# A change to a kernel

A Trainium2 kernel in raw Bass. Each change is traced through the code before it is run; then its result is given, and at the end why.

## The inputs

From the reference program:

~~~python
D_MODEL = 1024
BATCH = 1
SEQ = 256
DEPTH = 2
DEC_BATCH = 8
DEC_SEQ = 1
PAST_LEN = 2048
PAGE_SIZE = 128
HD_A = 64
H_A = D_MODEL // HD_A
D_A = H_A * HD_A
W_LORA = 64
A_LORA = 64
G_LORA = 128
A_COLS = 3 * D_A + W_LORA + A_LORA + G_LORA
RWKV_GN_EPS = 6.4e-4
HD_B = 128
H_B = D_MODEL // HD_B
D_B = H_B * HD_B
CONV_W = 4
GDN_CHUNK = 64
B_COLS = 4 * D_B + 2 * H_B
IN_COLS = A_COLS + B_COLS + 2 * D_MODEL
D_FF = 2816
N_SUB = 3
FFN_RES = 0.5
RMS_EPS = 1e-6
kernel_name = 'hybrid_rwkv7_gdn_macaron_decoder_step'
_drawn_inputs = setup_inputs
def setup_inputs(seed: int = 0) -> dict:
    key = jax.random.key(seed)
    ks = jax.random.split(key, 40)
    f32 = jnp.float32
    def nrm(k, shape, s):
        return jax.random.normal(k, shape, f32) * s
    def uni(k, shape, lo, hi):
        return jax.random.uniform(k, shape, f32, minval=lo, maxval=hi)
    return {
        'x_prompt': nrm(ks[0], (BATCH, SEQ, D_MODEL), 1.0),
        'x_sample': nrm(ks[1], (DEC_BATCH, DEC_SEQ, D_MODEL), 1.0),
        'c_prompt': nrm(ks[2], (BATCH, D_MODEL), 1.0),
        'c_sample': nrm(ks[3], (DEC_BATCH, D_MODEL), 1.0),
        'state_rwkv_shift': nrm(ks[4], (DEPTH, DEC_BATCH, A_COLS), 1.0),
        'state_rwkv_wkv': nrm(ks[5], (DEPTH, DEC_BATCH, H_A, HD_A, HD_A), 0.1),
        'state_gdn_conv': nrm(ks[6], (DEPTH, DEC_BATCH, CONV_W - 1, 3 * D_B), 0.5),
        'state_gdn_ssm': nrm(ks[7], (DEPTH, DEC_BATCH, H_B, HD_B, HD_B), 0.05),
        'w_ada': nrm(ks[8], (DEPTH, D_MODEL, 3 * N_SUB * D_MODEL), 0.5 * D_MODEL ** -0.5),
        'b_ada': nrm(ks[9], (DEPTH, 3 * N_SUB * D_MODEL), 0.02),
        'norm_pre': 1.0 + nrm(ks[10], (DEPTH, N_SUB, D_MODEL), 0.1),
        'norm_post': 1.0 + nrm(ks[11], (DEPTH, N_SUB, D_MODEL), 0.1),
        'ffn_up': nrm(ks[12], (DEPTH, 2, D_MODEL, 2 * D_FF), D_MODEL ** -0.5),
        'ffn_down': nrm(ks[13], (DEPTH, 2, D_FF, D_MODEL), D_FF ** -0.5),
        'w_in': nrm(ks[14], (DEPTH, D_MODEL, IN_COLS), D_MODEL ** -0.5),
        'w_out': nrm(ks[15], (DEPTH, D_MODEL, D_MODEL), D_MODEL ** -0.5),
        'rwkv_mu': uni(ks[16], (DEPTH, A_COLS), 0.0, 1.0),
        'rwkv_w0': uni(ks[17], (DEPTH, D_A), -6.0, -1.0),
        'rwkv_w2': nrm(ks[18], (DEPTH, W_LORA, D_A), 0.5 * W_LORA ** -0.5),
        'rwkv_a0': nrm(ks[19], (DEPTH, D_A), 0.1),
        'rwkv_a2': nrm(ks[20], (DEPTH, A_LORA, D_A), A_LORA ** -0.5),
        'rwkv_g2': nrm(ks[21], (DEPTH, G_LORA, D_A), G_LORA ** -0.5),
        'rwkv_k_k': 0.85 + nrm(ks[22], (DEPTH, D_A), 0.05),
        'rwkv_k_a': 1.0 + nrm(ks[23], (DEPTH, D_A), 0.05),
        'rwkv_r_k': nrm(ks[24], (DEPTH, H_A, HD_A), 0.1),
        'rwkv_ln_w': 1.0 + nrm(ks[25], (DEPTH, D_A), 0.1),
        'rwkv_ln_b': nrm(ks[26], (DEPTH, D_A), 0.02),
        'gdn_conv': nrm(ks[27], (DEPTH, CONV_W, 3 * D_B), CONV_W ** -0.5),
        'gdn_a_log': jnp.log(uni(ks[28], (DEPTH, H_B), 1.0, 16.0)),
        'gdn_dt_bias': jnp.log(jnp.expm1(uni(ks[29], (DEPTH, H_B), 0.001, 0.1))),
        'gdn_norm_w': 1.0 + nrm(ks[30], (DEPTH, HD_B), 0.1),
    }
def setup_inputs(seed=0):
    import zlib
    import numpy as np
    out = dict(_drawn_inputs(seed))
    spreads = {}
    factors = {'rwkv_ln_b': 8.0}
    for name, (base, spread) in spreads.items():
        noise = np.random.default_rng([zlib.crc32(name.encode()), seed]).standard_normal(out[name].shape)
        drawn = base * np.exp(spread * noise) if base else spread * noise
        out[name] = __import__('jax').numpy.asarray(drawn.astype(out[name].dtype))
    for name, factor in factors.items():
        out[name] = (out[name] * factor).astype(out[name].dtype)
    return out
~~~

## The kernel

This version passes the check below. Parts that the changes do not touch are left out, as marked.

~~~python
import itertools
from contextlib import ExitStack
import concourse.bass as bass
from concourse import mybir
F32, F32R = mybir.dt.float32, mybir.dt.float32r
ALU = mybir.AluOpType
ACT = mybir.ActivationFunctionType
AX_X = mybir.AxisListType.X
P = 128
DEPTH, D = 2, 1024
NT = D // P
NPR, NS = 256, 8
T = NPR + NS
C = 64
NC = NPR // C
NROW = NS + 1
H_A, HD_A = 16, 64
H_B, HD_B = 8, 128
A_COLS = 3 * D + 64 + 64 + 128
A_TILES = A_COLS // P
Q_COLS = 3 * D
Q_TILES = Q_COLS // P
AB_COL = A_COLS + Q_COLS
Z_COL = AB_COL + 2 * H_B
IN_COLS = Z_COL + D + 2 * D
D_FF = 2816
FT = D_FF // P
# ... lines 28 to 34 stand in the diff
TILE = NT * P
HI = 3
DOWN = ((0, 8), (8, 8), (16, 6))
ADA_N = 512
ADA_BLOCKS = 9 * D // ADA_N
ADA_UNITS = 4
ADA_FIRST, ADA_FFN, ADA_MIX, EDGE = 4, 10, 18, 3
UNITS = 16
# ... lines 43 to 48 stand in the diff
Y_BANKS = (4, 1)
B16 = 16
GATHER0, FETCH0, SOLVE0, STORE0 = (18, 30, 66), (19, 31, 67), (20, 32, 68), (22, 34, 69)
CLEAR0, SCATTER0, INV0 = (29, 35, 67), (30, 36, 70), (32, 38, 72)
class Signal:
    def __init__(self, sem, step=1):
        self.sem, self.step = sem, step
        self.reset()
    def reset(self):
        self.posted, self.base, self.taken = 0, 0, {}
    def layer_ends(self):
        self.base, self.taken = self.posted, {}
    def one(self):
        self.posted += 1
        return self.step
    def all(self):
        return self.nth(self.posted)
    def next(self, eng, n=1):
        self.taken[id(eng)] = self.taken.get(id(eng), 0) + n
        return self.at(self.taken[id(eng)])
    def at(self, n):
        return self.nth(self.base + n)
    def nth(self, n):
        assert n > 0
        return self.step * n
# ... lines 74 to 88 left out
def edge_pieces(l, sub):
    return EDGE if (l, sub) in ((0, 0), (0, 1), (0, 2), (1, 0)) else 0
def weight_plan():
# ... lines 92 to 95 left out
    def edge(l, sub):
        if edge_pieces(l, sub):
            edges.append(len(plan))
        plan.extend(units(edge_pieces(l, sub)))
    for l in range(DEPTH):
# ... lines 101 to 120 left out
    slot, before, nth_load = ([0] * len(plan) for _ in range(3))
# ... lines 122 to 136 left out
def build(nc, I, O):
    ctx = ExitStack()
    with ctx:
# ... lines 140 to 163 left out
        xT = sb("xT", NT, T)
# ... lines 165 to 172 left out
        big, big_r = sb_both("big", ZG)
# ... lines 174 to 194 left out
        h_lo = h_r[:, :, :]
# ... lines 196 to 254 left out
        rs = sb("rs", T)
        pcol = sb("pcol", 3 * P)
        ncol = sb("ncol", NT + A_TILES)
        modv = sb("modv", ADA_TILES, NROW)
        mod_a = sb("mod_a", 3 * NT, NROW)
# ... lines 260 to 290 left out
        banks = [ctx.enter_context(nc.psum_tensor(f"bank{n}", [P, 512], F32)) for n in range(8)]
# ... lines 292 to 306 left out
        x_ready = signal("x_ready")
        edge_tr = signal("edge_tr")
# ... lines 309 to 318 left out
        rs_ready = signal("rs_ready")
        scaled = signal("scaled")
        cut_ready = signal("cut_ready")
        h_ready = signal("h_ready")
# ... lines 323 to 329 left out
        st_out = signal("st_out", 16)
# ... lines 331 to 433 left out
        act_chain = signal("act_chain")
        dve_chain = signal("dve_chain")
# ... lines 436 to 438 left out
        def bm(ap, n):
            return ap.unsqueeze(1).to_broadcast([ap.shape[0], n, ap.shape[1]])
# ... lines 441 to 459 left out
        def gather(act, run):
# ... lines 461 to 467 left out
            for rows, cols, part_of in blocks():
                act.dma_start(lt_blocks[part_of, :, :].rearrange("u s t -> s u t"), lt[rows, :, cols]).then_inc(block_in.sem, block_in.one())
# ... lines 470 to 506 left out
        def scatter(act, run):
# ... lines 508 to 510 left out
            for rows, cols, part_of in blocks():
                act.dma_start(into[rows, :, 2 * cols.start:2 * cols.stop], t_blocks[part_of].rearrange("u s t w -> s u (t w)")).then_inc(block_out.sem, block_out.one())
# ... lines 513 to 543 left out
        def settled(act, run):
# ... lines 545 to 547 left out
            act.copy(lt[:, :, 0:32].rearrange("p u (a t) -> p u a t", t=B16), pair_cols(both, 5, 1, 0)).then_inc(inv_c.sem, inv_c.one())
        def invert_dve(dve, run, s):
# ... lines 550 to 552 left out
            if s % 2 == 0:
                by = level[:, n - 4, :].rearrange("p (a t) -> p a t", t=1 << n).unsqueeze(1).to_broadcast([P, UNITS, 32 >> n, 1 << n])
                dve.tensor_tensor(level_cols(x_b, n, 0), level_bank(2, n), by, ALU.mult).then_inc(inv_x.sem, inv_x.one())
# ... lines 556 to 563 left out
            dve.scalar_tensor_tensor(into, level_bank(3, 4), upper[:, n - 4:n - 3], tt_1, ALU.mult, ALU.add).then_inc(inv_t.sem, inv_t.one())
# ... lines 565 to 571 left out
        slot, before, nth_load = ring_slots(plan, in_mixing, edges)
# ... lines 573 to 581 left out
        def loaded(eng, n):
            eng.wait_ge(w_in_slot[slot[n]].sem, w_in_slot[slot[n]].nth(nth_load[n]))
# ... lines 584 to 600 left out
        with nc.Block() as block:
# ... lines 602 to 678 left out
            def _(sp):
# ... lines 680 to 703 left out
                def ends(m):
                    sp.wait_ge(ends_taken.sem, ends_taken.nth(m + 1))
                    for dst, rows, n in ((O["prompt_rwkv_shift"][m].rearrange("b (j f) -> (b j) f", f=P), 26, 0),
# ... lines 707 to 709 left out
                        sp.dma_start(dst, last[0:rows, n, :]).then_inc(side_out.sem, side_out.one())
# ... lines 711 to 716 left out
                for n in sorted(range(len(plan)), key=lambda n: before[n]):
                    if lora_layer < DEPTH and before[n] >= where[(lora_layer, "down0", 3 * NT - 1)]:
                        sp.wait_ge(lin_done.sem, done((lora_layer, "down0", 3 * NT - 1)))
                        for name, rows in (("w2", HALVES[0]), ("a2", HALVES[1])):
                            sp.dma_start(lora_w2a2[rows, :], I["rwkv_" + name][lora_layer]).then_inc(lora_in.sem, lora_in.one())
# ... lines 722 to 726 left out
            for l in range(DEPTH):
                @block.tensor
                def _(pe):
                    def mm(out, lhsT, rhs, start=True, stop=True):
                        return pe.matmul(out, lhsT, rhs, start=start, stop=stop)
                    def weights(key):
                        m, n = split_no[key], where[key]
                        kt, cols = tile_size(*key[1:])
                        pe.wait_ge(lo_ready.sem, lo_ready.nth(m + 1))
                        return (w_hi[:, m % HI, 0:kt * cols].rearrange("p (k n) -> p k n", k=kt),
                                ring_r[:, slot[n], 0:kt * cols].rearrange("p (k n) -> p k n", k=kt))
                    def linear(out, key, x_hi, x_lo, start=True, stop=True):
                        hi, lo = weights((l, *key))
# ... lines 740 to 745 left out
                    def enter(outs, keys, x_hi):
                        both = [weights((l, *key)) for key in keys]
                        for k in range(NT):
                            pe.wait_ge(h_ready.sem, h_ready.next(pe))
# ... lines 750 to 755 left out
                    def ada_piece():
                        b, u = divmod(next(pe_piece), ADA_UNITS + 1)
                        if u == ADA_UNITS:
                            pe.wait_ge(ada_evicted.sem, ada_evicted.nth(b + 1))
# ... lines 760 to 764 left out
                        if u == 0 and b:
                            pe.wait_ge(ada_taken.sem, ada_taken.nth(b))
# ... lines 767 to 792 left out
                    def ffn(i_ffn):
                        for t in range(FT):
# ... lines 795 to 802 left out
                            if i_ffn == 1 and t % 2 and t // 2 < H_B:
                                n = t // 2
                                rows, e = slice(32 * (n % 4), 32 * (n % 4) + NS), n // 4
# ... lines 806 to 829 left out
                    if l == 0:
                        pe.wait_ge(sel_ready.sem, sel_ready.next(pe))
                        pe.wait_ge(pool_done.sem, pool_done.nth(2))
# ... lines 833 to 854 left out
                    def loras(s):
                        if s == 0:
                            pe.wait_ge(lora_x.sem, lora_x.next(pe))
                            pe.wait_ge(lora_in.sem, lora_in.nth(2 * (l + 1)))
# ... lines 859 to 954 left out
                    def samples(s):
# ... lines 956 to 988 left out
                        if s == 12:
                            pe.wait_ge(s_act.sem, s_act.at(3))
                            mm(banks[7][:, 64:128], ones_half[:, :], rs[:, 0:64]).then_inc(s_pe.sem, s_pe.one())
# ... lines 992 to 1011 left out
                    def group_norm(j, s):
# ... lines 1013 to 1020 left out
                        if s == 1:
                            pe.wait_ge(gn_sq.sem, gn_sq.at(j + 1))
                            mm(out[:, NPR:2 * NPR], ones_half[:, :], gn_square).then_inc(gn_sum.sem, gn_sum.one())
                            if j == 0:
                                pe.wait_ge(g2_in.sem, g2_in.nth(3 + l))
# ... lines 1026 to 1109 left out
                    if l == 0:
                        pe.wait_ge(ada_taken.sem, ada_taken.nth(ADA_MIX + ADA_FFN - 4))
                    else:
                        pe.wait_ge(ada_taken.sem, ada_taken.nth(len(ada)))
# ... lines 1114 to 1130 left out
                    def sample_rows():
                        pe.wait_ge(zeroed.sem, zeroed.next(pe))
                        for n in range(H_B):
                            g, e = n % 4, n // 4
                            rows = slice(32 * g, 32 * g + NS)
# ... lines 1136 to 1183 left out
                    for o in range(NT):
                        if o >= 4:
                            pe.wait_ge(out_taken.sem, out_taken.at(base + o - 3))
                        linear(banks[o % 4][:, 0:T], ("out", o), hi_out, h_lo)
# ... lines 1188 to 1193 left out
                def _(act):
# ... lines 1195 to 1198 left out
                    def load_parameters(m):
# ... lines 1200 to 1216 left out
                        act.dma_start(O["sample_gdn_conv"][m, :, 0:2, :], I["state_gdn_conv"][m, :, 1:3, :]).then_inc(st_out.sem, st_out.one())
                    def ada_piece():
                        b, u = divmod(next(act_piece), ADA_UNITS + 1)
                        if u == ADA_UNITS - 1:
                            act.wait_ge(lin_done.sem, done((ada[b][0], "ada", ADA_UNITS * ada[b][1] + u)))
                            act.copy(ada_rows[:, :], banks[7][:, 0:ADA_N // 2]).then_inc(ada_evicted.sem, ada_evicted.one())
                            act.wait_ge(ada_evicted.sem, ada_evicted.all())
                        elif u == ADA_UNITS:
                            act.wait_ge(ada_sum.sem, ada_sum.nth(b + 1))
                            act.copy(modv[:, 4 * ada[b][1]:4 * ada[b][1] + 4, :],
                                     banks[7][:, 256:256 + 4 * NROW].rearrange("p (m r) -> p m r", m=4)).then_inc(ada_taken.sem, ada_taken.one())
# ... lines 1228 to 1231 left out
                    def rsqrt(out, ss, scale, eps):
                        act.activation(out, ss, ACT.Ln, bias=epsc[:, eps:eps + 1], scale=scale).then_inc(act_chain.sem, act_chain.one())
                        act.wait_ge(act_chain.sem, act_chain.all())
                        return act.activation(out, out, ACT.Exp, scale=-0.5)
                    def square_input(start=False, m=None):
                        for j in range(NT):
                            if j == 0 or not start:
                                act.wait_ge(x_ready.sem, x_ready.next(act))
                            act.activation(h[:, j, :], xT[:, j, :], ACT.Square).then_inc(sq_ready.sem, sq_ready.one())
                            if m and j == 6:
                                ada_pieces(edge_pieces(*m))
                        if start:
# ... lines 1244 to 1262 stand in the diff
                        act.wait_ge(rs_ready.sem, rs_ready.all())
                    def leave(o, bank, key, sub, square, scale=1.0):
                        act.wait_ge(lin_done.sem, done((l, *key)))
                        act.activation(square, bank[:, 0:T], ACT.Square, scale=scale).then_inc(sq_ready.sem, sq_ready.one())
                        act.activation(y[:, o, 0:NPR], bank[:, 0:NPR], ACT.Copy, scale=mod_g[:, NT * sub + o, 0:1])
                        act.copy(y[:, o, NPR:T], bank[:, NPR:T]).then_inc(out_taken.sem, out_taken.one())
                    def ffn(i_ffn):
                        enter(2 * i_ffn, hi_ffn)
                        act.preload_act_table_set(SILU_TANH)
                        for t in range(FT):
# ... lines 1273 to 1283 left out
                            if i_ffn == 1 and l + 1 < DEPTH and t == 2:
# ... lines 1285 to 1297 left out
                    if l == 0:
                        act.preload_act_table_set(SILU_TANH)
                        load_parameters(0)
                        act.wait_ge(pool_done.sem, pool_done.nth(2))
                        act.wait_ge(edge_tr.sem, edge_tr.nth(1))
                        act.activation(c32[:, :, 0:NROW], banks[6][:, 0:72].rearrange("p (r j) -> p j r", j=NT), ACT.Silu).then_inc(c_ready.sem, c_ready.one())
                        act.preload_act_table_set(LN_EXP)
                        act.wait_ge(pool_done.sem, pool_done.nth(3))
                        act.dma_start(masks[64:128, :, :], masks[0:64, :, :]).then_inc(g2_in.sem, g2_in.one())
                        act.dma_start(level[64:128, :, :], level[0:64, :, :]).then_inc(g2_in.sem, g2_in.one())
                        act.wait_ge(edge_tr.sem, edge_tr.nth(2))
                        for n in range(4):
                            a, j = n // 2, 4 * (n % 2)
                            act.copy(xT[:, j:j + 4, a * P:(a + 1) * P], banks[n][:, :].rearrange("p (j t) -> p j t", j=4))
                        act.copy(xT[:, :, NPR:T], banks[5][:, 0:64].rearrange("p (b j) -> p j b", j=NT)).then_inc(x_ready.sem, x_ready.one())
# ... lines 1313 to 1322 left out
                    def dense(t):
# ... lines 1324 to 1340 left out
                        else:
                            if i == NT:
                                act.wait_ge(y_done.sem, y_done.at(NC))
                            if i == NT + 7:
                                act.wait_ge(st_out.sem, st_out.all())
                                act.wait_ge(side_out.sem, side_out.nth(12 * (l + 1)))
                            o = act.copy(gates[:, i - NT, :], src)
                        o.then_inc(out_taken.sem, out_taken.one())
                    def loras(s):
                        for j in (2 * s, 2 * s + 1):
                            for g, bias in enumerate((w0, a0)):
                                act.wait_ge(lora_done.sem, lora_done.at(2 * j + g + 1))
                                act.activation(qk[:, NT * g + j, 3:T + 3], banks[2 + 2 * (j % 2) + g][:, 0:T], ACT.Sigmoid,
                                               bias=bias[:, j:j + 1]).then_inc(lora_taken.sem, lora_taken.one())
                    def prep(j, s):
                        if s == 0:
# ... lines 1357 to 1359 left out
                            act.activation(sq_t, pa[:, NT + j, 0:NPR], ACT.Square, scale=k_k[:, j:j + 1]).then_inc(kksq.sem, kksq.one())
                        if s == 1:
# ... lines 1362 to 1368 left out
                            act.activation(e_n, gc_i, ACT.Exp, scale=EXP_MHALF).then_inc(eg_ready.sem, eg_ready.one())
                            act.wait_ge(kkss.sem, kkss.at(j + 1))
                            rsqrt(rs_t, banks[6][:, 0:NPR], 1.0, 1).then_inc(kkrs.sem, kkrs.one())
                            act.copy(eg_end[:, j, :], e65[:, :, C]).then_inc(ends_eg.sem, ends_eg.one())
                        if s == 3:
# ... lines 1374 to 1378 left out
                            act.copy(pa[:, 2 * NT + j, 0:NPR], banks[3][:, 0:256]).then_inc(prod_act.sem, prod_act.one())
                    def conv_tap(m):
# ... lines 1381 to 1386 left out
                        act.activation(conv_acc[m], qk[:, i, 0:NPR], ACT.Copy, scale=convw[:, 0, i:i + 1]).then_inc(conv_tapped.sem, conv_tapped.one())
# ... lines 1388 to 1391 left out
                    def rwkv_seq(c, s):
                        if s == 0:
                            act.wait_ge(ws_done.sem, ws_done.at(c + 1))
                            act.copy(ws_a, banks[2][:, :].rearrange("p (j d) -> p j d", j=NT)).then_inc(ws_taken.sem, ws_taken.one())
# ... lines 1396 to 1398 left out
                        if s == 2:
                            act.wait_ge(y_done.sem, y_done.at(c + 1))
                            act.copy(pa[:, 0:NT, c * C:(c + 1) * C], banks[5][:, :].rearrange("p (j t) -> p j t", j=NT)).then_inc(y_taken.sem, y_taken.one())
                    def last_state():
                        act.wait_ge(mo_done.sem, mo_done.next(act))
                        act.copy(ws_a, banks[2][:, :].rearrange("p (j d) -> p j d", j=NT)).then_inc(mo_taken.sem, mo_taken.one())
                        act.wait_ge(mo_taken.sem, mo_taken.all())
                        for g in range(2):
                            act.dma_start(O["prompt_rwkv_wkv"][l, 0].rearrange("(j g) v k -> g v j k", g=2)[g],
                                          ws_a[64 * g:64 * g + 64, :, :]).then_inc(st_out.sem, st_out.one())
# ... lines 1409 to 1422 left out
                    def unit_scale(n):
# ... lines 1424 to 1428 left out
                        i.then_inc(act_chain.sem, act_chain.one())
                        act.wait_ge(act_chain.sem, act_chain.all())
                        act.activation(unit_rs_t, unit_rs_t, ACT.Exp, scale=-0.5).then_inc(unit_rs.sem, unit_rs.one())
                    def rows(s):
                        r3, r4 = g_row[3][0:8, :], g_row[4][0:8, :]
                        if s == 0:
                            act.wait_ge(y_done.sem, y_done.at(NC))
                            act.wait_ge(out_taken.sem, out_taken.at(NT + A_TILES + Q_TILES + 2))
                            act.activation(r3, abr[0:8, 0, :], ACT.Abs, bias=adt[0:8, 1:2]).then_inc(act_chain.sem, act_chain.one())
                            act.wait_ge(act_chain.sem, act_chain.all())
                            act.activation(r3, r3, ACT.Exp, scale=-1.0).then_inc(act_chain.sem, act_chain.one())
                            act.wait_ge(act_chain.sem, act_chain.all())
# ... lines 1441 to 1462 left out
                    def head_pair(i):
# ... lines 1464 to 1468 left out
                        for c in range(NC):
                            rows = banks[6][:, c * P:(c + 1) * P]
# ... lines 1471 to 1481 left out
                    def samples(s):
                        if s == 0:
                            act.wait_ge(swa_ready.sem, swa_ready.next(act))
                            act.wait_ge(sg_done.sem, sg_done.next(act))
                            act.activation(sv[:, 0, :, :].rearrange("p b j -> p j b"), swa[:, 0:NT, :], ACT.Exp, scale=-EXP_MHALF).then_inc(s_act.sem, s_act.one())
# ... lines 1487 to 1490 left out
                        if s == 3:
                            act.wait_ge(sv_pe.sem, sv_pe.next(act))
                            act.copy(svt[:, :, :], banks[6][:, 0:6 * C].rearrange("p (n d) -> p n d", n=6)).then_inc(svt_ready.sem, svt_ready.one())
                        if s == 10:
                            act.wait_ge(ys_pe.sem, ys_pe.next(act))
                            act.copy(pa[:, 0:NT, NPR:T], banks[7][:, 0:64].rearrange("p (b j) -> p j b", j=NT)).then_inc(ys_done.sem, ys_done.one())
                        if s == 11:
                            act.wait_ge(s_pe.sem, s_pe.at(4))
                            act.activation(rs[:, 0:64], banks[7][:, 0:64], ACT.Square).then_inc(s_act.sem, s_act.one())
                        if s == 12:
                            act.wait_ge(s_pe.sem, s_pe.at(5))
                            rsqrt(rs[:, 64:128], banks[7][:, 64:128], 1.0 / HD_A, 2).then_inc(s_act.sem, s_act.one())
                    def silus(s):
                        if 0 <= s < 2:
                            act.wait_ge(out_taken.sem, out_taken.at(NT + A_TILES + Q_TILES + 2 + NT))
                            ts = slice(4 * s, 4 * s + 4)
                            act.activation(zs[:, ts, :], zs[:, ts, :], ACT.Silu).then_inc(act_chain.sem, act_chain.one())
                        for g in ((), (0,), (1, 2), (3,))[s] if 0 <= s < 4 else ():
                            act.wait_ge(out_taken.sem, out_taken.at(NT + PROJ - 4 * (3 - g)))
                            ts = slice(4 * g, 4 * g + 4)
                            act.activation(gates[:, ts, :], gates[:, ts, :], ACT.Tanh, scale=0.5).then_inc(silu_tanh.sem, silu_tanh.one())
# ... lines 1512 to 1611 left out
                    def post_scale(c):
                        act.wait_ge(post_ss.sem, post_ss.at(c + 1))
                        if c and c < NC:
                            act.wait_ge(scaled.sem, scaled.at(2 * NT + c))
                        bank = banks[3 if c < NC else 0][:, 0:512 if c < NC else 64]
                        rsqrt(post_t[c][0], bank.rearrange("p (n t) -> p n t", n=H_B), 1.0 / HD_B, 0).then_inc(post_rs.sem, post_rs.one())
                    def post_cut(c):
                        act.wait_ge(scaled.sem, scaled.next(act))
                        act.copy(hi_out[:, :, post_cols[c]], y[:, :, post_cols[c]]).then_inc(cut_ready.sem, cut_ready.one())
                    for c in range(NC):
                        act.wait_ge(gc_y.sem, gc_y.at(c + 1))
                        post_square(c, [banks[b][:, 0:4 * C] for b in Y_BANKS]).then_inc(gc_yc.sem, gc_yc.one())
                        if c == 0:
                            act.wait_ge(sp_tr.sem, sp_tr.next(act))
                            act.copy(vk_rows, banks[3][:, :]).then_inc(sp_rows.sem, sp_rows.one())
# ... lines 1627 to 1643 left out
                    act.dma_start(O["prompt_gdn_ssm"][l, 0].rearrange("h k v -> k h v"), g_states[(NC - 1) % 2][:, :, :]).then_inc(st_out.sem, st_out.one())
                    def state_piece(t):
                        n, even = t // 2 - 1, t % 2 == 0
                        if t and even and n < H_B:
                            act.wait_ge(s2_done.sem, s2_done.at(n + 1))
                            act.dma_start(sample_state(O["sample_gdn_ssm"][l], n), gs_kept[n % 3]).then_inc(gk_out[n % 3].sem, gk_out[n % 3].one())
# ... lines 1650 to 1652 left out
                        if t in (2 * SAMP_STEPS + 1, 4 * SAMP_STEPS + 1):
                            vh = t // (2 * SAMP_STEPS) - 1
                            act.wait_ge(samp_done.sem, samp_done.at(vh + 1))
                            for g in range(2):
                                act.dma_start(
                                    state_ap(O["sample_rwkv_wkv"][l], g, vh),
                                    samp_both[vh][64 * g:64 * g + 64, :, :].rearrange("p v k -> p (v k)")).then_inc(samp_out.sem, samp_out.one())
                    def state_load(o):
                        if o < 3:
                            act.dma_start(gs_kept[o], sample_state(I["state_gdn_ssm"][l], o)).then_inc(gk_in[o].sem, gk_in[o].one())
                        elif o < 7:
# ... lines 1664 to 1673 left out
                    act.wait_ge(st_out.sem, st_out.all())
                @block.vector
                def _(dve):
                    def tt(out, a, b, op=ALU.mult):
                        return dve.tensor_tensor(out, a, b, op)
                    def stt(out, a, s, b, op0, op1):
                        return dve.scalar_tensor_tensor(out, a, s, b, op0, op1)
                    def take_parameters():
                        dve.wait_ge(tr_done.sem, tr_done.next(dve))
                        for g, rows in enumerate((120, 83, 96)):
                            i = dve.tensor_copy(pcol[:, g * P:g * P + rows], banks[4][:, g * P:g * P + rows])
# ... lines 1685 to 1689 left out
                        dve.tensor_scalar(ncol[:, 0:NT], k_a, -1.0, 1.0, ALU.mult, ALU.add)
                        dve.tensor_scalar(ncol[:, NT:NT + A_TILES], mu, -1.0, 1.0, ALU.mult, ALU.add)
                        tt(shp[:, :, :], shp[:, :, :], bc(mu, NS)).then_inc(dve_chain.sem, dve_chain.one())
                        dve.wait_ge(dve_chain.sem, dve_chain.all())
                    def conditioning(first, last):
                        dve.wait_ge(ada_taken.sem, ada_taken.nth(ada.index((l, last - 1)) + 1))
                        m = slice(4 * first, 4 * last)
                        tt(modv[:, m, :], modv[:, m, :], bc(bada[:, m], NROW), ALU.add).then_inc(dve_chain.sem, dve_chain.one())
                        dve.wait_ge(dve_chain.sem, dve_chain.all())
                    def scales(s):
                        sub, m = slice(NT * s, NT * (s + 1)), 3 * NT * s
                        stt(mod_a[:, sub, :], modv[:, m + NT:m + 2 * NT, :], 1.0, bc(npre[:, sub], NROW), ALU.add, ALU.mult).then_inc(dve_chain.sem, dve_chain.one())
                        dve.wait_ge(dve_chain.sem, dve_chain.all())
                    def gate_of(s):
                        sub, m = slice(NT * s, NT * (s + 1)), 3 * NT * s
# ... lines 1705 to 1734 stand in the diff
                        tt(ys, ys, mod_g[:, NT * s:NT * (s + 1), 1:NROW]).then_inc(dve_chain.sem, dve_chain.one())
                        dve.wait_ge(dve_chain.sem, dve_chain.all())
                        dve.wait_ge(rs_ready.sem, rs_ready.next(dve))
                        for j in range(NT + 1):
                            if j < NT:
                                tt(y[:, j, :], y[:, j, :], rs[:, :]).then_inc(dve_chain.sem, dve_chain.one())
                                normed = dve_chain.all()
                            if j:
                                dve.wait_ge(dve_chain.sem, before_it)
                                tt(xT[:, j - 1, :], xT[:, j - 1, :], y[:, j - 1, :], ALU.add).then_inc(x_ready.sem, x_ready.one())
                            before_it = normed
                    def next_layer():
                        dve.wait_ge(ada_taken.sem, ada_taken.nth(ada.index((l + 1, ADA_FFN - 1)) + 1))
                        m = slice(0, 4 * ADA_FFN)
                        tt(modv[:, m, :], modv[:, m, :], bc(bada[:, m], NROW), ALU.add).then_inc(dve_chain.sem, dve_chain.one())
# ... lines 1750 to 1753 left out
                    def ffn(i_ffn):
                        sub_in(2 * i_ffn, hi_ffn)
                        for t in range(FT):
                            for g in range(2):
                                ahead(dve, low, (l, f"up{i_ffn}", 2 * t + g))
                            if i_ffn == 0 and l == 0 and t == GATE_AT:
# ... lines 1760 to 1768 left out
                            tt(hid_lo[:, t, :], hid, hid_hi[:, t, :].bitcast(F32), ALU.subtract).then_inc(hid_ready.sem, hid_ready.one())
                            dve.wait_ge(hid_ready.sem, hid_ready.all())
                            if i_ffn == 1:
                                state_piece(t)
                        for n in range(3 * NT):
                            ahead(dve, low, (l, f"down{i_ffn}", n))
                        if i_ffn == 0 and l == 0:
                            conditioning(ADA_FIRST + 2, ADA_FFN)
                            scales(1)
                        if i_ffn == 1 and l + 1 < DEPTH:
                            take_parameters()
# ... lines 1780 to 1786 stand in the diff
                    for m in range(0 if l else 2):
                        low(dve, m)
                    ffn(0)
                    sub_in(1, hi_in)
                    if l == 0:
                        dve.wait_ge(pool_done.sem, pool_done.nth(3))
                        dve.wait_ge(g2_in.sem, g2_in.nth(2))
                        stt(centre[:, :], ones_half[:, :], -1.0 / HD_A, ident[:, :], ALU.mult, ALU.add)
                        dve.tensor_reduce(upper[:, :], level[:, :, :], AX_X, ALU.add).then_inc(dve_chain.sem, dve_chain.one())
                        dve.wait_ge(dve_chain.sem, dve_chain.all())
                        for n in range(2):
                            i = dve.tensor_scalar(upper[:, n:n + 1], upper[:, n:n + 1], 0.5 ** (4 + n), 1.0, ALU.mult, ALU.add)
# ... lines 1799 to 1803 left out
                    def dense(t):
                        k, (kind, i) = t, TILES[t]
                        ahead(dve, low, (l, kind, i))
                        if k < A_TILES:
                            dve.wait_ge(out_taken.sem, out_taken.at(NT + k + 1))
                            stt(pa[:, i, 1:NPR], banks[k % 2][:, 0:NPR - 1], mu[:, i:i + 1], pa[:, i, 1:NPR], ALU.mult,
# ... lines 1810 to 1814 left out
                    def prep(j, s):
                        r, k, v = (pa[:, NT * n + j, 0:NPR] for n in range(3))
                        if s == 0:
# ... lines 1818 to 1820 left out
                            dve.tensor_scalar(f_t, sa[j], k_a[:, j:j + 1], ncol[:, j:j + 1], ALU.mult, ALU.add)
                            dve.tensor_tensor_scan(gc_i, carry[:, 0:NPR], sw[j], 0.0, ALU.mult, ALU.add).then_inc(scanned.sem, scanned.one())
                        if s == 2:
# ... lines 1824 to 1829 left out
                            stt(kkn, k, k_k[:, j:j + 1], rs_t, ALU.mult, ALU.mult)
                            settle(tt(kp_t, f_t, k))
                            tt(kb_t, kkn, sa[j])
                            stt(rkk, r, r_k[:, j:j + 1], kp_t, ALU.mult, ALU.mult)
# ... lines 1834 to 1839 left out
                        if s == 3:
# ... lines 1841 to 1845 left out
                            for dst, bank in ((prod_b, 4), (prod_k, 5)):
                                i = tt(dst[:, us, :], banks[bank][:, :].rearrange("p (u t) -> p u t", u=NC),
                                       bm(masks[:, :, :].rearrange("p a t -> p (a t)"), NC))
# ... lines 1849 to 1886 left out
                    def rows(s):
                        row = [r[0:8, :] for r in g_row]
                        if s == 0:
# ... lines 1890 to 1897 left out
                            tt(row[2][:, 0:NPR].rearrange("p (c t) -> p c t", t=C),
                               gcv[:, :, C - 1:C].to_broadcast([8, NC, C]), gcv, ALU.subtract).then_inc(gdn_rows_d.sem, gdn_rows_d.one())
                        if s == 1:
# ... lines 1901 to 1904 left out
                            stt(row[7], row[6], -1.0, row[1], ALU.mult, ALU.mult).then_inc(rows_ready.sem, rows_ready.one())
# ... lines 1906 to 1988 left out
                    def sample_step(s):
# ... lines 1990 to 1997 left out
                        if s == 9:
                            v_t = svt[:, 4, :]
                            settle(stt(ssm_t[:, 1, :], ssm[:, 0, :], ssm_c[:, 0:1], ssm[:, 1, :], ALU.mult, ALU.subtract))
                            stt(ssm[:, 1, :], v_t, ssm_c[:, 1:2], ssm_t[:, 1, :], ALU.mult, ALU.subtract).then_inc(ys_ready.sem, ys_ready.one())
# ... lines 2002 to 2062 left out
                    def post(c):
# ... lines 2064 to 2067 left out
                        tt(yc, yc, pa[:, 0:NT, post_cols[c]], ALU.add).then_inc(scaled.sem, scaled.one())
                    def post_low(c):
                        dve.wait_ge(cut_ready.sem, cut_ready.next(dve))
                        tt(h_lo[:, :, post_cols[c]], y[:, :, post_cols[c]], hi_out[:, :, post_cols[c]].bitcast(F32), ALU.subtract).then_inc(merged.sem, merged.one())
# ... lines 2072 to 2119 left out
                    def state_piece(t):
# ... lines 2121 to 2132 left out
                        if t and t % 2 == 0 and n <= 2 * SAMP_STEPS:
                            vh, step = divmod(n - 1, SAMP_STEPS)
                            st, vs = samp_both[vh], slice(32 * vh, 32 * vh + 32)
                            if step == 0:
                                dve.wait_ge(sa_in[vh].sem, sa_in[vh].next(dve, 2))
                                i = tt(st, st, bm(w_s, 32))
                            elif step == 1:
                                i = tt(samp_t, bc(ssm[:, 0, vs], C), bm(b_s, 32))
                            elif step == 2:
                                i = tt(st, st, samp_t, ALU.subtract)
                            elif step == 3:
                                i = tt(samp_t, bc(v_s[:, vs], C), bm(k_s, 32))
# ... lines 2145 to 2153 left out
                        ahead(dve, low, (l, "out", o))
                    for e in range(2):
                        i = tt(vnx[:, e, :, :], bm(vnrow[:, e, :], NS), bc(delta[:, :], P))
                    i.then_inc(vnx_ready.sem, vnx_ready.one())
                    dve.wait_ge(vnx_ready.sem, vnx_ready.all())
                    sub_out(1)
                    ffn(1)
                for s in signals:
                    if s is not x_ready:
# ... lines 2163 to 2190 stand in the diff
_INS = ["x_prompt", "x_sample", "c_prompt", "c_sample", "state_rwkv_shift", "state_rwkv_wkv", "state_gdn_conv",
        "state_gdn_ssm", "w_ada", "b_ada", "norm_pre", "norm_post", "ffn_up", "ffn_down", "w_in", "w_out", "rwkv_mu",
        "rwkv_w0", "rwkv_w2", "rwkv_a0", "rwkv_a2", "rwkv_g2", "rwkv_k_k", "rwkv_k_a", "rwkv_r_k", "rwkv_ln_w",
        "rwkv_ln_b", "gdn_conv", "gdn_a_log", "gdn_dt_bias", "gdn_norm_w"]
_OUTS = [("y_prompt", (1, NPR, D)), ("y_sample", (NS, 1, D)),
         ("prompt_rwkv_shift", (DEPTH, 1, A_COLS)), ("prompt_rwkv_wkv", (DEPTH, 1, H_A, HD_A, HD_A)),
         ("prompt_gdn_conv", (DEPTH, 1, 3, Q_COLS)), ("prompt_gdn_ssm", (DEPTH, 1, H_B, HD_B, HD_B)),
         ("sample_rwkv_shift", (DEPTH, NS, A_COLS)), ("sample_rwkv_wkv", (DEPTH, NS, H_A, HD_A, HD_A)),
         ("sample_gdn_conv", (DEPTH, NS, 3, Q_COLS)), ("sample_gdn_ssm", (DEPTH, NS, H_B, HD_B, HD_B))]
def kernel(**inputs):
# ... lines 2201 to 2214 left out
~~~

## The check

Each version is built for the chip and then run in the instruction-level simulator with its race detector on. The run must end, and the outputs must be finite and agree with the reference within bounds. A version can fail by a data race, a semaphore race, a deadlock, NaN or inf, wrong values, a read of memory that it has not written, or a refusal by the build. The simulator fills memory that was never written with NaN and refuses most reads of bytes that still belong to an earlier tile.

## Change 1, to the kernel above

~~~diff
--- before.py
+++ after.py
@@ -28,7 +28,7 @@
 PROJ = A_TILES + Q_TILES + 2 + 3 * NT
 ADA_TILES = 9 * NT
 FFN_RES = 0.5
-BEHIND, GATE_AT = 3, 16
+GATE_AT = 16
 RMS_EPS, L2A_EPS, L2B_EPS, GN_EPS = 1e-6, 1e-12, 1e-6, 6.4e-4
 EXP_MHALF = 0.6065306597126334
 RING = 5
@@ -43,6 +43,7 @@
 HALVES = (slice(0, 64), slice(64, 128))
 LN_EXP, SILU_TANH, SIGMOID = "natural_log_exp_and_others", "silu_and_others", "sigmoid_and_others"
 TURNS = 76
+X_DONE = 1 + 3 * DEPTH * NT
 PREP0, CONV0, SEQ0, MOUT, LAST_AT = 5, 28, 42, 54, 55
 UNIT0, ROWS0, HEAD0, GN0, SAMP0, SILU0 = 55, 55, 58, 63, 67, 72
 HEADS = (0, 4, 1, 5, 2, 6, 3, 7)
@@ -1244,19 +1245,10 @@
                             ada_pieces(ADA_UNITS)
                         normalise()
                     def enter(sub, hi):
-                        for j in range(NT + 1):
-                            if j < NT:
-                                if l or sub:
-                                    act.wait_ge(scaled.sem, scaled.next(act))
-                                elif j == 0:
-                                    act.wait_ge(scaled.sem, scaled.next(act, NT))
-                                act.activation(h[:, j, 0:NPR], h[:, j, 0:NPR], ACT.Identity, bias=modv[:, 3 * NT * sub + j, 0:1],
-                                               scale=mod_a[:, NT * sub + j, 0:1]).then_inc(act_chain.sem, act_chain.one())
-                                affine = act_chain.all()
-                            if j:
-                                act.wait_ge(act_chain.sem, before_it)
-                                act.copy(hi[:, j - 1, :], h[:, j - 1, :]).then_inc(cut_ready.sem, cut_ready.one())
-                            before_it = affine
+                        for j in range(NT):
+                            act.wait_ge(scaled.sem, scaled.next(act))
+                            act.activation(hi[:, j, 0:NPR], h[:, j, 0:NPR], ACT.Identity,
+                                           bias=modv[:, 3 * NT * sub + j, 0:1]).then_inc(cut_ready.sem, cut_ready.one())
                     def normalise():
                         act.wait_ge(ss_done.sem, ss_done.next(act))
                         rsqrt(rs[:, :], banks[0][:, 0:T], 1.0, 0).then_inc(rs_ready.sem, rs_ready.one())
@@ -1705,30 +1697,30 @@
                         stt(mod_g[:, sub, :], modv[:, m + 2 * NT:m + 3 * NT, :], FFN_RES,
                             bc(npost[:, sub], NROW), ALU.mult, ALU.mult).then_inc(dve_chain.sem, dve_chain.one())
                         dve.wait_ge(dve_chain.sem, dve_chain.all())
-                    def scaled_x(j):
-                        tt(h[:, j, 0:NPR], xT[:, j, 0:NPR], rs[:, 0:NPR]).then_inc(scaled.sem, scaled.one())
-                    def first_scales():
+                    def sub_in(s, hi):
+                        rows, bias = y[:, :, NPR:T], modv[:, 3 * NT * s:3 * NT * s + NT, :]
+                        def scaled_x(j):
+                            stt(h[:, j, 0:NPR], xT[:, j, 0:NPR], mod_a[:, NT * s + j, 0:1], rs[:, 0:NPR],
+                                ALU.mult, ALU.mult).then_inc(scaled.sem, scaled.one())
+                        dve.wait_ge(x_ready.sem, x_ready.all())
+                        tt(rows, xT[:, :, NPR:T], mod_a[:, NT * s:NT * (s + 1), 1:NROW]).then_inc(dve_chain.sem, dve_chain.one())
+                        dve.wait_ge(dve_chain.sem, dve_chain.all())
                         dve.wait_ge(rs_ready.sem, rs_ready.next(dve))
-                        tt(h[:, :, NPR:T], xT[:, :, NPR:T], bm(rs[:, NPR:T], NT)).then_inc(dve_chain.sem, dve_chain.one())
-                        for j in range(1, NT):
-                            scaled_x(j)
-                    def sub_in(s, hi):
-                        begun = l == 0 and s == 0
-                        hs, shift = h[:, :, NPR:T], modv[:, 3 * NT * s:3 * NT * s + NT, 1:NROW]
-                        if not begun:
-                            dve.wait_ge(rs_ready.sem, rs_ready.next(dve))
-                            tt(hs, xT[:, :, NPR:T], bm(rs[:, NPR:T], NT)).then_inc(dve_chain.sem, dve_chain.one())
+                        scaled_x(0)
+                        tt(rows, rows, bm(rs[:, NPR:T], NT)).then_inc(dve_chain.sem, dve_chain.one())
+                        scaled_x(1)
                         dve.wait_ge(dve_chain.sem, dve_chain.all())
-                        for b, op in ((mod_a[:, NT * s:NT * (s + 1), 1:NROW], ALU.mult), (shift, ALU.add)):
-                            tt(hs, hs, b, op).then_inc(dve_chain.sem, dve_chain.one())
-                            dve.wait_ge(dve_chain.sem, dve_chain.all())
-                        for j in range(NT + BEHIND):
-                            if j < (1 if begun else NT):
-                                scaled_x(j)
-                            if j >= BEHIND:
-                                n = j - BEHIND
-                                dve.wait_ge(cut_ready.sem, cut_ready.next(dve))
-                                tt(h_lo[:, n, :], h[:, n, :], hi[:, n, :].bitcast(F32), ALU.subtract).then_inc(h_ready.sem, h_ready.one())
+                        tt(rows, rows, bias[:, :, 1:NROW], ALU.add).then_inc(dve_chain.sem, dve_chain.one())
+                        dve.wait_ge(dve_chain.sem, dve_chain.all())
+                        dve.tensor_copy(hi[:, :, NPR:T], rows).then_inc(dve_chain.sem, dve_chain.one())
+                        dve.wait_ge(dve_chain.sem, dve_chain.all())
+                        tt(h_lo[:, :, NPR:T], rows, hi[:, :, NPR:T].bitcast(F32), ALU.subtract)
+                        for j in range(NT):
+                            dve.wait_ge(cut_ready.sem, cut_ready.next(dve))
+                            stt(h_lo[:, j, 0:NPR], h[:, j, 0:NPR], bias[:, j, 0:1], hi[:, j, 0:NPR].bitcast(F32),
+                                ALU.add, ALU.subtract).then_inc(h_ready.sem, h_ready.one())
+                            if j + 2 < NT:
+                                scaled_x(j + 2)
                     def sub_out(s):
                         dve.wait_ge(out_taken.sem, out_taken.at((NT, NT + PROJ + NT, NT + PROJ + 2 * NT)[s]))
                         ys = y[:, :, NPR:T]
@@ -1780,7 +1772,6 @@
                             next_layer()
                         sub_out(2 * i_ffn)
                     if l == 0:
-                        first_scales()
                         take_parameters()
                         conditioning(0, ADA_FIRST)
                         scales(0)
@@ -2163,28 +2154,28 @@
                         s.layer_ends()
             @block.tensor
             def _(pe):
-                pe.wait_ge(x_ready.sem, x_ready.nth(1 + 3 * NT * DEPTH))
-                for a in range(2):
-                    for j in range(NT):
+                for j in range(NT):
+                    pe.wait_ge(x_ready.sem, x_ready.nth(X_DONE - NT + j + 1))
+                    for a in range(2):
                         n = a * NT + j
                         pe.transpose(banks[n // 4][:, (n % 4) * P:(n % 4 + 1) * P], xT[:, j, a * P:(a + 1) * P], ident[:, :])
-                for j in range(NT):
                     i = pe.transpose(banks[4 + j // 4][0:NS, (j % 4) * P:(j % 4 + 1) * P], xT[:, j, NPR:T], ident[:, :])
-                i.then_inc(edge_tr.sem, edge_tr.one())
+                    if j % 4 == 3:
+                        i.then_inc(edge_tr.sem, edge_tr.one())
             @block.scalar
             def _(act):
-                act.wait_ge(edge_tr.sem, edge_tr.nth(3))
-                flat = y[:, :, :].rearrange("p j t -> p (j t)")
-                for n in range(4):
-                    i = act.copy(flat[:, n * 512:(n + 1) * 512], banks[n][:, :])
-                i.then_inc(act_chain.sem, act_chain.one())
+                flat = y[:, :, :].rearrange("p j t -> p (j t)")[:, 0:2 * D].rearrange("p (a g f) -> p a g f", a=2, g=2)
                 hf = h[:, :, :].rearrange("p j t -> p (j t)")
-                for n in range(2):
-                    i = act.copy(hf[0:NS, n * 512:(n + 1) * 512], banks[4 + n][0:NS, :])
-                i.then_inc(act_chain.sem, act_chain.one())
+                rows = O["y_prompt"][0].rearrange("(a p) (g f) -> p a g f", p=P, g=2)
+                for g in range(2):
+                    act.wait_ge(edge_tr.sem, edge_tr.nth(3 + g))
+                    for a in range(2):
+                        i = act.copy(flat[:, a, g, :], banks[2 * a + g][:, :])
+                    i.then_inc(act_chain.sem, act_chain.one())
+                    act.wait_ge(act_chain.sem, act_chain.all())
+                    act.dma_start(rows[:, :, g, :], flat[:, :, g, :]).then_inc(st_out.sem, st_out.one())
+                    act.copy(hf[0:NS, g * 512:(g + 1) * 512], banks[4 + g][0:NS, :]).then_inc(act_chain.sem, act_chain.one())
                 act.wait_ge(act_chain.sem, act_chain.all())
-                act.dma_start(O["y_prompt"][0].rearrange("(a p) f -> p a f", p=P),
-                                          flat[:, 0:2 * D].rearrange("p (a f) -> p a f", a=2)).then_inc(st_out.sem, st_out.one())
                 act.dma_start(O["y_sample"].rearrange("b a f -> (b a) f"), hf[0:NS, 0:D]).then_inc(st_out.sem, st_out.one())
                 act.wait_ge(st_out.sem, st_out.all())
                 assert next(pe_piece) == next(act_piece) == len(ada) * (ADA_UNITS + 1)
~~~

### Trace

1. Hunks, in order.
- a: drops `BEHIND`.
- b: adds `X_DONE` = 1 + 3·2·8 = 49.
- c: ScalarE `enter` waits on `scaled` once per tile and writes `hi[:, j, 0:NPR]` from `h` plus bias; posts `cut_ready`; `act_chain` use dropped.
- d: VectorE `sub_in` rewritten: `rows` in `y[:, :, NPR:T]`; writes `h`, `hi`, `h_lo`; uses `x_ready`, `rs_ready`, `scaled`, `cut_ready`, `h_ready`, `dve_chain`.
- e: drops `first_scales()`.
- f: final transposes per tile, banks 0–5, waits on `x_ready` per tile, `edge_tr` posted twice; copies and the `y_prompt` DMA split by `g`.

2. `x_ready.all()` in `sub_in`. For l=0, s=0, ScalarE's block is traced before VectorE's. The printed ScalarE post is the `xT` copy (1); the other posts are in `sub_out`, on VectorE. Total 1 + 6·8 = 49 agrees with the old `1 + 3 * NT * DEPTH`. `x_ready` is exempt from `layer_ends`. So `all()` is 1, 9, 17, 25, 33, 41 at the six entries: positive and reachable, and it covers VectorE's own writes of `xT`.

3. `scaled` counts. Old: 8 posts per sublayer (7+1 for the first). New: `scaled_x(0)`, `scaled_x(1)`, then j+2 for j = 0..5, giving tiles 2..7: 8 posts. ScalarE takes 8 by `next(act)`. `post_scale`'s `scaled.at(2 * NT + c)` still lines up. `rs_ready.next(dve)` is taken once per `sub_in`, replacing the one in `first_scales`. `cut_ready` and `h_ready` keep 8 each.

4. Deadlock in the ping-pong? VectorE posts `scaled` 1, 2; ScalarE writes `hi` 0, 1, posts `cut_ready` 1, 2. j=0: VectorE waits `cut_ready` 1, posts `scaled` 3. j=5: posts `scaled` 8. j=7: waits `cut_ready` 8, which needs `scaled` 8, already posted. No cycle. The new `enter` waits on `scaled` 1, which in l=0 follows `scales(0)`; the old one waited for all eight, also after `scales(0)`.

5. Write to `h` over the squares. `square_input` writes `h[:, j, :]`, TensorE sums it, `normalise` waits `ss_done` then posts `rs_ready`. `scaled_x(0)` follows `dve.wait_ge(rs_ready...)`, so this closes. The `h_lo = h_r[:, :, :]` name suggests an alias of `h`; the declaration is left out. If aliased, `h_lo[:, :, NPR:T]` is written after the same `rs_ready` wait, and `h_lo[:, j, 0:NPR]` after `cut_ready` j+1, which ScalarE posts on completing its read of `h[:, j]`. The VectorE read of `h[:, j]` after its own `scaled_x(j)` is ordered through `scaled` → ScalarE → `cut_ready`.

6. `rows` written before `rs_ready`: who last used `y[:, :, NPR:T]`? In `sub_out`, VectorE reads `y[:, j-1, :]` in the adds that post `x_ready`; `x_ready.all()` waits for all eight. `leave` writes `y` only after matmuls that wait `h_ready`, posted after the last read of `rows`. At l=0, s=0 `rows` is written before it is read. Whether `y` aliases a startup buffer lies in left-out lines.

7. Chain inside `rows`. The multiply by `mod_a` is waited; `rs` is read after `rs_ready`; each in-place step is followed by `dve_chain.all()`; `tensor_copy(hi...)` is waited before the subtract reads `hi`. The subtract into `h_lo[:, :, NPR:T]` carries no increment. TensorE reads it after `h_ready` 1, posted by a later VectorE instruction. The Trainium skill, "PSUM — Partial Sum Buffer", states that the VectorE queue is strict FIFO and that an increment attached to an engine instruction fires on its completion; the later `stt` posts after a sequencer wait on `cut_ready`. The passing code relies on a last-instruction increment over several VectorE writes (`vnx_ready`), and here the FIFO order is what covers the reader on another engine. `hi[:, :, NPR:T]` is firmly covered by `dve_chain`.

8. VectorE writing `hi[:, :, NPR:T]` against older users of `hi`. It follows `rs_ready`, which follows this sublayer's `ss_done`, a TensorE post after the previous sublayer's matmuls; matmuls complete in program order. ScalarE writes disjoint columns 0:256. `hi` is read with `.bitcast(F32)`, so it is a narrower-precision view; its dtype is left out. ScalarE wrote it before with `act.copy`, now with Identity plus bias pointer, and VectorE with a cast copy into SBUF. Nothing printed makes either illegal.

9. Values. Old prompt: (x·rs)·a + b. New: `h` = (x·a)·rs, `hi` = round(`h` + b), `h_lo` = (`h` + b) − `hi`. The sum is `h` + b. `bias[:, j, 0:1]` equals `modv[:, 3*NT*s + j, 0:1]`, the index ScalarE uses. Samples: ((x·a)·rs) + shift, rows 1:9, shape [128, 8, 8]. `mod_a` is ready: `scales(0)` precedes `ffn(0)`, `scales(1)` lies inside it. ScalarE's read of `modv` is ordered through `scaled`.

10. Final TensorE loop. j=0 waits 49−8+1 = 42, the post for tile 0 of the last `sub_out`; j=7 waits 49. Tile j goes to bank j//4 (a=0), 2 + j//4 (a=1), 4 + j//4. So j = 0..3 fill banks 0, 2, 4 and post `edge_tr` 3; j = 4..7 fill banks 1, 3, 5 and post 4. The old wait was `nth(3)`, so two earlier posts is consistent. Early writes to banks: post 42 follows `out_taken` (all `leave` reads) and `rs_ready`, which ScalarE posts after reading bank 0. Closed for ScalarE readers; VectorE's bank reads come earlier in its stream than its waits in `sub_out`.

11. Bank conflicts. g=0 reads banks 0, 2, 4 while TensorE writes 1, 3, 5: different banks. g=1 waits `edge_tr` 4.

12. ScalarE writes into `y` while VectorE still runs `sub_out`? `flat` covers elements 0:2048 of `y` flattened as (j t), T = 264. `flat[:, a, g, :]` starts at a·1024 + g·512. For g=0: a=0 is 0:512, tiles 0 and 1 (tile 1 is 264:528). a=1 is 1024:1536: tile 3 is 792:1056, tile 4 is 1056:1320, tile 5 is 1320:1584. So g=0, a=1 overwrites `y[:, 4, :]` and most of `y[:, 5, :]`.

13. What orders that write? Only `edge_tr.nth(3)`, posted after j=3, which waited `x_ready` 45: the add for tile 3. VectorE's stream then is: normalise `y[:, 4]` (before add 3), add 3 (45), normalise `y[:, 5]`, add 4 reading `y[:, 4]` (46), normalise `y[:, 6]`, add 5 reading `y[:, 5]` (47). The read of `y[:, 4]` and the write and read of `y[:, 5]` come after post 45. ScalarE's own `x_ready.next(act)` waits belong to `square_input`, which takes posts up to 41 for the six sublayer entries. The old code waited for 49 before any transpose, which closed this. Now nothing orders `act.copy(flat[:, 1, 0, :], banks[2][:, :])` against those VectorE accesses.

14. Remaining. `hf` in `h` is free after the last FFN. DMA shapes are both [128, 2, 512]; each DMA follows `act_chain.all()`. g=1 writes 512:1024 and 1536:2048, disjoint from the g=0 DMA source.

15. Weighing. Steps 2–11 close. Step 13 leaves two engines on `y` tiles 4 and 5 with no semaphore path between them, whatever the timing. If VectorE happens to finish first the values stay right, but the accesses are still unordered; wrong values would be only a consequence. The forecast is a data race in SBUF at the final evacuation.

Verdict before the run: it fails with a data race (chance of passing: 6 in 100).

### Result

The version failed with a data race.

~~~text
RaceCondition: Single-core race (core 0)
WRITE(y) without proper synchronization with prior op READ(y) which is DVE instruction #2130, but this WRITE is only synchronized with DVE instructions through #2128.
Prior Instruction I-26538 : DVE TensorTensor wait:S[dve_chain]>=746 out=[dt.float32@xT_set+1056:[[2112, 128], [1, 264]]] in=[dt.float32@xT_set+1056:[[2112, 128], [1, 264]], dt.float32@y_set+1056:[[2112, 128], [1, 264]]] op=AluOpType.add  update:S[x_ready]++1
Current Instruction I-26585 : ACT TensorCopy out=[dt.float32@y_set+1024:[[2112, 128], [1, 512]]] in=[dt.float32@bank2_set:[[512, 128], [1, 512]]]  update:S[act_chain]++1
~~~

## Trying a fix

Step 13 found it: the ScalarE write at `y_set+1024` (512 elements) meets the unfinished add of tile 4, DVE #2130 at +1056; `edge_tr` covers only #2128, post 45. The write ends at 1536, inside tile 5, so ScalarE needs post 47, `X_DONE - NT + 6`.

~~~diff
--- before.py
+++ after.py
@@ -2168,4 +2168,5 @@
                 hf = h[:, :, :].rearrange("p j t -> p (j t)")
                 rows = O["y_prompt"][0].rearrange("(a p) (g f) -> p a g f", p=P, g=2)
+                act.wait_ge(x_ready.sem, x_ready.nth(X_DONE - NT + 6))
                 for g in range(2):
                     act.wait_ge(edge_tr.sem, edge_tr.nth(3 + g))
~~~

Post 47 comes from the add that reads `y[:, 5, :]`, so the adds of tiles 4 and 5 and both normalising writes precede the first copies. For g=1, `edge_tr` 4 already follows post 49. VectorE reaches 47 without any wait on these copies, so no cycle appears, and later increments come from the same queue after the counted ones. The left-out users of banks 4 and 5 and of `h` remain the risk of a second race. Chance of passing: 90 in 100.

The patched version passed the check.

The run confirms that the wait for post 47 orders the copies behind the adds of tiles 4 and 5, and that no second fault shows in the simulator; the patched version was not run on a chip. The patch cures the fault. It gives up an overlap: the g=0, a=0 copy touches only tiles 0 and 1, yet now waits too. The wait could stand just before the a=1 copy.

## Why change 1 failed

The rule is in the Trainium skill, "Trainium Architecture — The Big Picture": engines run in parallel and only semaphores order them. The original kernel staged through `y` too, protected by the wait for all 49 posts before any transpose. A chip would be harmed whenever the copy overtakes the add (not run): output data would be added into tile 4 of `xT` in place of `y[:, 4, :]`.

The trace in hindsight. Steps 12 and 13 decided it, and both hold: they set the extent of the staging write against the posts that the copy had waited for.

Steps 5, 6 and 8 rested on left-out declarations (`h_r`, `y`, the dtype of `hi`), step 2 on the count of printed `x_ready` posts, and step 14 on `h` being free after the last FFN. The patched version keeps the new `sub_in` and `enter` and still stages in `y` and `h`. Its pass settles those doubts and step 7's subtract without an increment for the simulator, not for the chip.

To carry over. When one final wait is split into per-tile waits so that evacuation starts early, map the staging writes in elements onto the tiles of the reused buffer. Check that the last use of every overlapped tile, read or write, is ordered before the staging write, by the count waited for or by another chain of waits.
